# A change to a kernel

A Trainium2 kernel in Tile for eight cores. Each change is traced through the code before it is run; then its result is given, and at the end why.

## The inputs

From the reference program:

~~~python
D_MODEL = 1024
BATCH = 1
SEQ = 256
DEPTH = 2
GRID_W = 64
CTX_LEN = 256
HEAD_DIM = 64
A_HEADS = 8
A_KV_HEADS = 2
A_GROUP = A_HEADS // A_KV_HEADS
B_HEADS = 4
B_V_DIM = 2 * HEAD_DIM
C_GROUPS = 4
C_GROUP_DIM = 128
N_BRANCH = 3
BRANCH_W = 512
A_Q_W = A_HEADS * HEAD_DIM
A_KV_W = A_KV_HEADS * HEAD_DIM
B_QK_W = B_HEADS * 2 * HEAD_DIM
B_V_W = B_HEADS * B_V_DIM
C_W = C_GROUPS * C_GROUP_DIM
GATE_W = N_BRANCH * D_MODEL
IN_W = A_Q_W + 2 * A_KV_W + 2 * B_QK_W + B_V_W + C_W + GATE_W
D_FF = ((8 * D_MODEL // 3 + 127) // 128) * 128
N_MOD = 9
Q_BLOCK = 128
ROPE_THETA = 10000.0
EPS = 1e-6
kernel_name = "hybrid_gqa_diffattn_fourier_macaron_dit"
_drawn_inputs = setup_float32
def setup_float32(seed: int = 0) -> dict:
    key = jax.random.key(0)
    ks = jax.random.split(key, 16)
    f32 = jnp.float32
    d = D_MODEL
    x = jax.random.normal(ks[0], (BATCH, SEQ, d), f32)
    c = jax.random.normal(ks[1], (BATCH, d), f32)
    ctx = jax.random.normal(ks[2], (BATCH, CTX_LEN, d), f32)
    c_ctx = jax.random.normal(ks[3], (d,), f32)
    w_ada = jax.random.normal(ks[4], (DEPTH, d, N_MOD * d), f32) * (0.5 * d ** -0.5)
    b_ada = jax.random.normal(ks[5], (DEPTH, N_MOD * d), f32) * 0.02
    norm_g = 1.0 + 0.05 * jax.random.normal(ks[6], (DEPTH, 3, d), f32)
    ffn_wi = jax.random.normal(ks[7], (DEPTH, 2, d, 2 * D_FF), f32) * d ** -0.5
    ffn_wo = jax.random.normal(ks[8], (DEPTH, 2, D_FF, d), f32) * D_FF ** -0.5
    w_in = jax.random.normal(ks[9], (DEPTH, d, IN_W), f32) * d ** -0.5
    qk_g = 1.0 + 0.05 * jax.random.normal(ks[10], (DEPTH, 4, HEAD_DIM), f32)
    diff_lam = 0.1 * jax.random.normal(ks[11], (DEPTH, 4, HEAD_DIM), f32)
    diff_subln_g = 1.0 + 0.05 * jax.random.normal(ks[12], (DEPTH, B_V_DIM), f32)
    w_branch = jax.random.normal(ks[13], (DEPTH, N_BRANCH, BRANCH_W, d), f32) * BRANCH_W ** -0.5
    w_out = jax.random.normal(ks[14], (DEPTH, d, d), f32) * d ** -0.5
    return {"x": x, "c": c, "ctx": ctx, "c_ctx": c_ctx, "w_ada": w_ada, "b_ada": b_ada,
            "norm_g": norm_g, "ffn_wi": ffn_wi, "ffn_wo": ffn_wo, "w_in": w_in, "qk_g": qk_g,
            "diff_lam": diff_lam, "diff_subln_g": diff_subln_g, "w_branch": w_branch, "w_out": w_out}
def setup_float32(seed=0):
    import zlib
    import numpy as np
    out = dict(_drawn_inputs(seed))
    spreads = {}
    factors = {'norm_g': 2.842, 'qk_g': 8.0, 'diff_lam': 4.433, 'diff_subln_g': 6.854}
    for name, (base, spread) in spreads.items():
        noise = np.random.default_rng([zlib.crc32(name.encode()), seed]).standard_normal(out[name].shape)
        drawn = base * np.exp(spread * noise) if base else spread * noise
        out[name] = __import__('jax').numpy.asarray(drawn.astype(out[name].dtype))
    for name, factor in factors.items():
        out[name] = (out[name] * factor).astype(out[name].dtype)
    return out
def setup_inputs():
    return {k: jnp.asarray(v).astype(jnp.bfloat16) for k, v in setup_float32(0).items()}
~~~

## The kernel

This version passes the check below. Parts that the changes do not touch are left out, as marked.

~~~python
import math
import numpy as np
import concourse.bass as bass
from concourse import mybir
F32 = mybir.dt.float32
F16 = mybir.dt.float16
BF = mybir.dt.bfloat16
I32 = mybir.dt.int32
A = mybir.AluOpType
AF = mybir.ActivationFunctionType
X = mybir.AxisListType.X
G8 = [list(range(8))]
EPS = 1e-6
AX = ("core_a", "core_b", "hbm")
ET = mybir.EngineType
ALL = (ET.PE, ET.Activation, ET.DVE, ET.Pool)
def input_shard_spec():
    return {
        "x": (None, None, AX),
        "ctx": (None, None, AX),
        "c": (None, AX),
        "c_ctx": (AX,),
        "w_ada": (None, AX, None),
        "ffn_wo": (None, None, None, AX),
        "w_branch": (None, None, None, AX),
        "w_out": (None, None, AX),
    }
def kernel(tc, ins, outs):
    nc = tc.nc
    V, S, P, T = nc.vector, nc.scalar, nc.gpsimd, nc.tensor
    pid = nc.partition_id()
    half = pid % 2
    inv = np.power(10000.0, -np.arange(16, dtype=np.float64) / 16)
    tt_ = np.arange(256)
    ang = np.concatenate([(tt_ // 64)[:, None] * inv, (tt_ % 64)[:, None] * inv], -1)
    cosT = np.tile(np.cos(ang).T, (4, 1)).astype(np.float32)
    sinT = np.tile(np.sin(ang).T, (4, 1)).astype(np.float32)
# ... lines 38 to 56 left out
    cs = cs.reshape(2, 128, 2, 256).transpose(1, 0, 2, 3).reshape(128, 1024).astype(np.float16)
    concs = nc.inline_tensor(cs, name="concs")
    dd = np.arange(128)
    td = 2 * np.pi / 128 * np.outer(dd, dd)
    cd = np.stack([np.cos(td), np.sin(td)], 1).reshape(128, 2, 2, 64) / math.sqrt(128.0)
    cd = cd.transpose(2, 0, 1, 3).reshape(2, 128, 128).astype(np.float16)
    concd = nc.inline_tensor(np.ascontiguousarray(cd), name="concd")
    with (
        tc.sbuf_pool(name="wts", bufs=1) as wp,
        tc.sbuf_pool(name="cst", bufs=1) as cp,
        tc.sbuf_pool(name="comm", bufs=1) as mp,
        tc.sbuf_pool(name="work", bufs=2) as kp,
# ... lines 69 to 72 left out
    ):
        def acc(dt=F32, n=512):
            t = ap_.tile([128, n], dt, name="acc", tag="acc")
            return t
        def msc(dt=F32, n=512):
            t = qp.tile([128, n], dt, name="msc", tag="msc")
            return t
        dma = nc.sync.dma_start
        dma2 = nc.scalar.dma_start
        warm = cp.tile([1, 2], F32, name="warm")
        V.memset(warm[:], 0.0)
        S.activation(warm[:], warm[:], AF.Tanh)
        cc_b = cp.tile([2, 128], BF, name="cc_b")
        dma(out=cc_b[0:1, :], in_=ins["c"][:, :])
        dma(out=cc_b[1:2, :], in_=ins["c_ctx"][:].rearrange("(o j) -> o j", o=1))
        wq = []
        WINDOW = [2]
        behind = []
        def wdma(out, in_):
            d = nc.sync.dma_start(out=out, in_=in_)
            if behind:
                tc.add_manual_dep(d.ins, behind.pop().name, mybir.DependencyInfo(mybir.DependencyClass.Sync, mybir.DependencyReason.DATA), reason="after an exchange")
            if len(wq) >= WINDOW[0]:
                tc.add_manual_dep(d.ins, wq[-WINDOW[0]].name, mybir.DependencyInfo(mybir.DependencyClass.Sync, mybir.DependencyReason.DATA), reason="weight window")
            wq.append(d.ins)
        wada = [None, None]
        def load_ada(l, m0, m1):
            if wada[l] is None:
                wada[l] = wp.tile([128, 9216], BF, name="wada", tag="wada")
            for m in range(m0, m1, 2):
                e = min(m + 2, m1)
                wdma(out=wada[l][:, m * 1024:e * 1024], in_=ins["w_ada"][l][:, m * 1024:e * 1024])
        c32 = cp.tile([128, 770], F32, name="c32")
        idb = cp.tile([128, 128], BF, name="idb")
        idh = cp.tile([128, 128], F16, name="idh")
        dma2(out=idb[:], in_=conidb[:, :])
        load_ada(0, 0, 2)
        xin = {}
        for s, nm in (("x", "x"), ("c", "ctx")):
            xin[s] = cp.tile([128, 2, 128], BF, name=f"xin{s}")
            dma2(out=xin[s][:], in_=ins[nm][0].rearrange("(t p) d -> p t d", p=128))
        bn = cp.tile([24, 128], BF, name="bn")
        dma(out=bn[0:16, :], in_=ins["b_ada"][0, 0:2048].rearrange("(m j) -> m j", j=128))
        dma(out=bn[16:24, :], in_=ins["norm_g"][0, 0].rearrange("(m j) -> m j", j=128))
        sm_b = cp.tile([36, 128], BF, name="sm_b")
        lamb = cp.tile([1, 512], BF, name="lamb")
        selt = cp.tile([6, 2, 128], BF, name="selt")
        cst = cp.tile([128, 2, 2, 256], F16, name="cst")
        cdt = cp.tile([128, 128], F16, name="cdt")
        def load_small():
            dma(out=sm_b[0:18, :], in_=ins["b_ada"].rearrange("l (m s j) -> (l m) s j", s=8, j=128)[:, bass.ds(pid, 1), :])
            dma(out=sm_b[18:24, :], in_=ins["norm_g"].rearrange("l k j -> (l k) j")[:, bass.ds(pid * 128, 128)])
            dma(out=sm_b[24:32, 0:64], in_=ins["qk_g"].rearrange("l k j -> (l k) j"))
            dma(out=sm_b[24:32, 64:128], in_=ins["qk_g"].rearrange("l k j -> (l k) j"))
            dma(out=sm_b[32:34, :], in_=ins["diff_subln_g"][:, :])
            dma(out=lamb[:], in_=ins["diff_lam"].rearrange("l k j -> (l k j)").rearrange("(o n) -> o n", o=1))
            dma(out=selt[:].rearrange("p a b -> p (a b)"), in_=consel[:, :])
            wdma(out=c32[:], in_=con32[:, :])
        wi, wo, win, wbA, wbB, wbC, wout = {}, {}, {}, {}, {}, {}, {}
        def load_wi(l, i):
            t = wp.tile([128, 8, 2, 352], BF, name=f"wi{l}{i}", tag="wi", bufs=2)
            for g in range(2):
                for q in range(2):
                    wdma(out=t[:, 4 * q:4 * q + 4, g, :], in_=ins["ffn_wi"][l, i][512 * q:512 * q + 512, bass.ds(pid * 352 + g * 2816, 352)].rearrange("(k p) c -> p k c", p=128))
            wi[l, i] = t
        def load_wo(l, i):
            t = wp.tile([128, 22, 128], BF, name=f"wo{l}{i}", tag="wo", bufs=2)
            v = ins["ffn_wo"][l, i].rearrange("(r j) c -> r j c", r=8)
            for b0, j0, nb in ((0, 0, 8), (8, 128, 8), (16, 256, 6)):
                wdma(out=t[:, b0:b0 + nb, :], in_=v[:, j0:j0 + 16 * nb, :].rearrange("r (a b) c -> r a (b c)", a=16))
            wo[l, i] = t
        def load_win(l, which):
            if l not in win:
                win[l] = wp.tile([128, 8, 1088], BF, name=f"win{l}", tag="win")
            t = win[l]
            c2, c4 = pid // 2, pid // 4
            pieces = [(0, 64, pid * 64), (64, 64, 640 + c4 * 64), (128, 128, 768 + c2 * 128),
                      (256, 128, 1280 + c2 * 128), (384, 128, 1792 + c2 * 128), (512, 128, 2304 + c2 * 128),
                      (640, 64, 512 + c4 * 64)] + [(704 + 128 * i, 128, 2816 + 1024 * i + pid * 128) for i in range(3)]
            for i in which:
                o, n, src = pieces[i]
                for q in range(2 if i in GATES and l else 1):
                    e = 4 if i in GATES and l else 8
                    wdma(out=t[:, e * q:e * q + e, o:o + n], in_=ins["w_in"][l][e * 128 * q:e * 128 * (q + 1), bass.ds(src, n)].rearrange("(k p) c -> p k c", p=128))
        def load_mix(l):
            for d, i, nm in ((wbA, 0, "a"), (wbC, 2, "c")):
                t = wp.tile([128, 4, 128], BF, name=f"wb{nm}{l}", tag=f"wb{nm}")
                wdma(out=t[:], in_=ins["w_branch"][l, i].rearrange("(p k) c -> p k c", k=4))
                d[l] = t
            t = wp.tile([128, 4, 128], BF, name=f"wbb{l}", tag="wbb")
            wdma(out=t[:], in_=ins["w_branch"][l, 1].rearrange("(k p) c -> p k c", p=128))
            wbB[l] = t
            t = wp.tile([128, 8, 128], BF, name=f"wout{l}", tag="wout")
            wdma(out=t[:], in_=ins["w_out"][l].rearrange("(p k) c -> p k c", k=8))
            wout[l] = t
        QKVU, GATES = (3, 6, 2, 0, 1, 4, 5), (7, 8, 9)
        load_wi(0, 0)
        load_small()
        load_ada(0, 2, 5)
        load_wo(0, 0)
        load_win(0, QKVU)
        load_ada(0, 5, 9)
        WINDOW[0] = 1
        load_win(0, GATES)
        dma(out=cst[:].rearrange("p a b c -> p (a b c)"), in_=concs[:, :])
        dma(out=cdt[:], in_=concd[bass.ds(half, 1), :, :].rearrange("o p c -> p (o c)"))
        load_mix(0)
        WINDOW[0] = 1
        load_wi(0, 1)
        load_wo(0, 1)
        load_wi(1, 0)
        load_wo(1, 0)
        def load_rest():
            WINDOW[0] = 2
            load_ada(1, 0, 9)
        def load_last():
            behind.append(last_hs[0])
            load_win(1, QKVU)
            WINDOW[0] = 1
            load_mix(1)
            load_win(1, GATES)
            load_wi(1, 1)
            load_wo(1, 1)
        id32 = c32[:, 0:128]
        cosv, sinv = c32[:, 128:384], c32[:, 384:640]
        rotv, blkv = c32[:, 640:768], c32[:, 768:770]
        wsrc = cp.tile([128, 512], F16, name="wsrc")
        P.memset(wsrc[:], 0.25)
        V.tensor_copy(idh[:], idb[:])
        ones = cp.tile([128, 128], F32, name="ones")
        V.memset(ones[:], 1.0)
        onesb = cp.tile([2, 128], BF, name="onesb")
        V.memset(onesb[:], 1.0)
        roth = cp.tile([128, 128], F16, name="roth")
        wps = fp_.tile([128, 512], F32, name="wps")
        region = {}
        def ordered(*engines):
            if "m" in region:
                region.pop("m").__exit__(None, None, None)
            if engines:
                region["m"] = tc.manual_schedule(engines=set(engines))
                region["m"].__enter__()
        ordered(*ALL)
        def fill(n):
            for _ in range(n):
                T.matmul(wps[:], lhsT=wsrc[:, 0:128], rhs=wsrc[:], start=True, stop=True)
        def rsqrt(x, n, tag):
            y = kp.tile([128, n], F32, name=f"rq_y{tag}")
            t = kp.tile([128, n], F32, name=f"rq_t{tag}")
            V.tensor_scalar(out=y[:].bitcast(I32), in0=x[:].bitcast(I32), scalar1=-0.5, scalar2=float(0x5F3759DF),
                            op0=A.mult, op1=A.add)
            for _ in range(2):
                V.tensor_tensor(out=t[:], in0=y[:], in1=y[:], op=A.mult)
                V.scalar_tensor_tensor(out=t[:], in0=t[:], scalar=-0.5, in1=x[:], op0=A.mult, op1=A.mult)
                V.scalar_tensor_tensor(out=y[:], in0=t[:], scalar=1.5, in1=y[:], op0=A.add, op1=A.mult)
            return y
        fill(6)
        smp = msc(BF, 64)
        T.transpose(smp[:, 0:2], cc_b[:], idb[0:2, 0:2])
        th_ = cp.tile([128, 2], F32, name="c_th")
        S.activation(th_[:], smp[:, 0:2], AF.Tanh, scale=0.5)
        sc = cp.tile([128, 2], F32, name="c_sc")
        V.scalar_tensor_tensor(out=sc[:], in0=th_[:], scalar=1.0, in1=smp[:, 0:2], op0=A.add, op1=A.mult)
        V.tensor_scalar(out=sc[:], in0=sc[:], scalar1=0.5, scalar2=None, op0=A.mult)
        csl = cp.tile([128, 4], F16, name="csl")
        V.tensor_copy(csl[:, 0:2], sc[:])
        V.tensor_tensor(out=csl[:, 2:4], in0=sc[:], in1=csl[:, 0:2], op=A.subtract)
        mods = {}
        acols, gates = {}, {}
        SI = {"x": 0, "c": 1}
        blk = {}
        def block(n, *outs_):
            close()
            blk["ctx"] = tc.collective(replica_groups=G8, shared_outs=list(outs_), sems=n, stream="p")
            blk["cc"] = blk["ctx"].__enter__()
            blk["n"] = 0
        def close():
            if "ctx" in blk:
                blk.pop("ctx").__exit__(None, None, None)
        def send(d, sr, **kw):
            cc = blk["cc"]
            r = cc.sems[blk["n"]]
            blk["n"] += 1
            cc.wait_inc(r, cc.remote_dma_broadcast_einops(d, sr, remote_sem=r, **kw), acquire=[d])
        def gather(d, sr):
            send(d, sr, repeat="R p f -> S p R f")
        nbuf, hbuf = {}, {}
        def nag(l, k, s, tag):
            n = 2 if (l, k) == (0, 1) else 1
            t = mp.tile([128, n, 8, 258], F16, name=f"nag{l}{k}{s}", tag=tag)
            sg = mp.tile([128, 8, 2], F32, name=f"sg{l}{k}{s}")
            nbuf[l, k, s] = (t, sg)
            return [t[:], sg[:]]
        def hidt(key, s, tag, pool=None):
            t = (pool or mp).tile([128, 22, 256], F16, name=f"hid_{tag}{len(hbuf)}", tag=tag)
            hbuf[key] = t
            return t[:]
        sm = cp.tile([128, 34], F32, name="sm")
        def ada_part(l, m0, m1):
            n = m1 - m0
            ps = acc()
            for m in range(n):
                for k in range(8):
                    i = m * 8 + k
                    T.matmul(ps[:, i * 4:i * 4 + 4], lhsT=wada[l][:, ((m0 + m) * 8 + k) * 128:((m0 + m) * 8 + k + 1) * 128],
                             rhs=csl[:], start=True, stop=True)
            hi = cp.tile([128, 72, 2], F32, name="ada_hi", tag="ada_hi")
            pv = ps[:, 0:n * 32].rearrange("p (i f) -> p i f", f=4)
            S.activation(hi[:, 0:n * 8, :], pv[:, :, 0:2], AF.Copy)
            return pv, hi
        def stats(s, sq=None):
            if sq is None:
                sq = kp.tile([128, 256], F32, name=f"sq{s}", tag="tn")
                S.activation(sq[:], h[s][:], AF.Square)
            sp = msc(F32, 2)
            for t in range(2):
                T.matmul(sp[:, t:t + 1], lhsT=sq[:, t * 128:(t + 1) * 128], rhs=ones[:, 0:1], start=True, stop=True)
            st = mp.tile([128, 2], F32, name=f"st{s}")
            S.activation(st[:], sp[:, 0:2], AF.Copy)
            return st
        h, raw, sgs, sts = {}, {}, {}, {}
        for s in "xc":
# ... lines 295 to 297 left out
            h[s] = kp.tile([128, 256], F32, name=f"h{s}")
            V.tensor_copy(h[s][:], tp[:, 0:256])
            hb = mp.tile([128, 256], BF, name=f"hraw{s}", tag=f"nsrc{s}")
            V.tensor_copy(hb[:], tp[:, 0:256])
            raw[s] = (hb, mp.tile([128, 8, 256], BF, name=f"raw{s}", tag=f"hid{s}"))
            sgs[s] = mp.tile([128, 8, 2], F32, name=f"sg{s}0")
        fill(4)
        pv, hi = ada_part(0, 0, 2)
        part = mp.tile([128, 16, 2], F32, name="ada_p0")
        V.tensor_tensor(out=part[:], in0=pv[:, :, 2:4], in1=hi[:, 0:16, :], op=A.add)
        for s in "xc":
            sts[s] = stats(s)
        got = mp.tile([128, 8, 32], F32, name="ada_g0")
# ... lines 311 to 318 left out
        T.transpose(bp[:, 0:24], bn[:], idb[0:24, 0:24])
        bnT = cp.tile([128, 24], F32, name="bnT")
        V.tensor_copy(bnT[:], bp[:, 0:24])
        fill(5)
        nrm = {s: (None, sgs[s]) for s in "xc"}
        rcs = {}
        def rdve(s):
            sg = nrm[s][1]
            ms = kp.tile([128, 2], F32, name=f"ms{s}")
            V.tensor_reduce(out=ms[:], in_=sg[:].rearrange("p r f -> p f r"), axis=X, op=A.add)
            V.tensor_scalar(out=ms[:], in0=ms[:], scalar1=1.0 / 1024, scalar2=EPS, op0=A.mult, op1=A.add)
            y = rsqrt(ms, 2, "n" + s)
            hl = kp.tile([128, 2, 2], BF, name=f"hl{s}")
            V.tensor_copy(hl[:, :, 0], y[:])
            V.tensor_tensor(out=hl[:, :, 1], in0=y[:], in1=hl[:, :, 0], op=A.subtract)
            rcs[s] = hl
        md0 = cp.tile([128, 16, 2], F32, name="md0")
        V.tensor_reduce(out=md0[:].rearrange("p m f -> p (m f)"), in_=got[:].rearrange("p r f -> p f r"), axis=X, op=A.add)
        a0 = cp.tile([128, 8, 2], F32, name="a0")
        def first_norm(s):
            si = SI[s]
            V.tensor_tensor(out=md0[:, :, si], in0=md0[:, :, si], in1=bnT[:, 0:16], op=A.add)
            V.scalar_tensor_tensor(out=a0[:, :, si], in0=md0[:, 8:16, si], scalar=1.0, in1=bnT[:, 16:24], op0=A.add, op1=A.mult)
            dst = mp.tile([128, 1, 8, 258], F16, name=f"nag0{s}", tag=f"nagA{s}")
            V.tensor_copy(dst[:, 0, :, 256:257], md0[:, 0:8, si:si + 1])
            V.tensor_scalar(out=dst[:, 0, :, 257:258], in0=md0[:, 0:8, si:si + 1], scalar1=0.5, scalar2=None, op0=A.mult)
            for k in range(8):
                if s == "c" or k % 3 < 2:
                    V.tensor_scalar(out=dst[:, 0, k, 0:256], in0=raw[s][1][:, k, :], scalar1=a0[:, k, si:si + 1], scalar2=None, op0=A.mult)
                else:
                    S.activation(dst[:, 0, k, 0:256], raw[s][1][:, k, :], AF.Copy, scale=a0[:, k, si:si + 1])
            nrm[s] = (dst, sgs[s])
        first_norm("x")
        rdve("x")
        def ada(l, m0, m1, got):
            n = m1 - m0
            pv, hi = ada_part(l, m0, m1)
            part = mp.tile([128, 8, n, 2], F32, name=f"ada_p{l}{m0}")
            V.tensor_tensor(out=part[:].rearrange("p s m f -> p m s f"),
                            in0=pv[:, :, 2:4].rearrange("p (m s) f -> p m s f", s=8),
                            in1=hi[:, 0:n * 8, :].rearrange("p (m s) f -> p m s f", s=8), op=A.add)
            send(got[:], part[:].rearrange("p s m f -> p s (m f)"), rearrange="R p S f -> S p R f")
            def finish():
                md = cp.tile([128, n, 2], F32, name=f"mod{l}{m0}")
                V.tensor_reduce(out=md[:].rearrange("p m f -> p (m f)"), in_=got[:].rearrange("p r f -> p f r"), axis=X, op=A.add)
                V.tensor_tensor(out=md[:], in0=md[:], in1=sm[:, l * 9 + m0:l * 9 + m1].unsqueeze(2).to_broadcast([128, n, 2]), op=A.add)
                for m in range(n):
                    mods[l, m0 + m] = md[:, m, :]
                for k in range(3):
                    if m0 <= 3 * k + 1 < m1:
                        a = cp.tile([128, 2], F32, name=f"acol{l}{k}")
                        V.tensor_scalar(out=a[:], in0=mods[l, 3 * k + 1], scalar1=1.0, scalar2=sm[:, 18 + l * 3 + k:19 + l * 3 + k],
                                        op0=A.add, op1=A.mult)
                        acols[l, k] = a
                    if m0 <= 3 * k + 2 < m1:
                        g = cp.tile([128, 2], F32, name=f"gate{l}{k}")
                        V.tensor_scalar(out=g[:], in0=mods[l, 3 * k + 2], scalar1=(0.5 if k == 1 else 0.25), scalar2=None, op0=A.mult)
                        gates[l, k] = g
            return finish
        def norm_send(nxt, s):
            l, k = nxt
            si = SI[s]
            n = 2 if (l, k) == (0, 1) else 1
            dst, sg = nbuf[l, k, s]
            a = acols[l, k][:, si:si + 1]
            sh = mods[l, 3 * k][:, si:si + 1]
            src = mp.tile([128, n, 258], F16, name=f"nsrc{s}{n}", tag=f"nsrc{s}")
            V.tensor_copy(src[:, 0, 256:257], sh)
            V.tensor_scalar(out=src[:, 0, 257:258], in0=sh, scalar1=0.5, scalar2=None, op0=A.mult)
            V.tensor_scalar(out=src[:, 0, 0:256], in0=h[s][:], scalar1=a, scalar2=None, op0=A.mult)
            gather(dst[:, 0, :, :], src[:, 0, :])
            sq = kp.tile([128, 256], F32, name=f"sq{s}", tag="tn")
            S.activation(sq[:], h[s][:], AF.Square)
            if n == 2:
                V.scalar_tensor_tensor(out=src[:, 1, 0:256], in0=h[s][:], scalar=a, in1=src[:, 0, 0:256], op0=A.mult, op1=A.subtract)
                V.tensor_tensor(out=src[:, 1, 256:257], in0=sh, in1=src[:, 0, 256:257], op=A.subtract)
                V.memset(src[:, 1, 257:258], 0.0)
                gather(dst[:, 1, :, :], src[:, 1, :])
            nrm[s] = (dst, sg)
            def squares():
                st = stats(s, sq)
                gather(sg[:], st[:])
            return squares
        def rchain(s):
            if s not in rcs:
                rdve(s)
            rc = rcs.pop(s)
            rp = msc(BF, 256)
            for t in range(2):
                T.transpose(rp[0:2, t * 128:(t + 1) * 128], rc[:, t, :], idb[:])
            rrow = op_.tile([2, 256], BF, name=f"rrow{s}")
            S.activation(rrow[:], rp[0:2, 0:256], AF.Copy)
            return rrow
        def rbcast(s, rrow):
            rb = msc(F32, 256)
            T.matmul(rb[:, 0:256], lhsT=onesb[:], rhs=rrow[:], start=True, stop=True)
            R = op_.tile([128, 256], F32, name=f"R{s}")
            S.activation(R[:], rb[:, 0:256], AF.Copy)
            return R
        NB = (8, 8, 6)
        last_hs = [None]
        hids = {}
        def f1_pre(l, i, s, n=1):
            out = []
            for g in range(n):
                p = acc()
                for k in range(8):
                    T.matmul(p[:, 0:258], lhsT=wi[l, i][:, k, g, 0:128], rhs=nrm[s][0][:, 0, k, :], start=k == 0, stop=k == 7)
                out.append(p)
            return out
        def f1(l, i, s, early=False, at={}, pre=None, mid=False):
            dst = nrm[s][0]
            hid = hbuf["f", l, i, s]
            hids[s] = hid
            w = wi[l, i]
            def mm(t, g, inside=None):
                if pre is not None and t == 0 and g < len(pre):
                    return pre[g]
                m = 16 * NB[t]
                p = acc()
                for k in range(8):
                    T.matmul(p[0:m, 0:258], lhsT=w[:, k, g, 128 * t:128 * t + m],
                             rhs=dst[:, 0, k, :], start=k == 0, stop=k == 7)
                    if k == 4 and inside is not None:
                        inside()
                at.get(2 * t + g, lambda: None)()
                return p
            held = {}
            def epi_a(t, pg, pu):
                nb = NB[t]
                m = 16 * nb
                lean = (l, i) != (0, 0)
                bc = kp.tile([128, 3], F32, name=f"fb{s}")
                g1 = kp.tile([128, 256], F32, name="g1")
                V.tensor_tensor(out=g1[0:m, :], in0=pg[0:m, 0:256], in1=R[0:m, :], op=A.mult)
                V.tensor_copy(bc[0:m, 0:2], pg[0:m, 256:258])
                tn = kp.tile([128, 256], F32, name="tn")
                S.activation(tn[0:m, :], g1[0:m, :], AF.Tanh, scale=0.5, bias=bc[0:m, 1:2])
                u1 = kp.tile([128, 256], F32, name="u1")
                V.tensor_tensor(out=u1[0:m, :], in0=pu[0:m, 0:256], in1=R[0:m, :], op=A.mult)
                V.tensor_copy(bc[0:m, 2:3], pu[0:m, 256:257])
                if lean and t == 2:
                    g2 = kp.tile([128, 256], F16, name="g2")
                    S.activation(g2[0:m, :], g1[0:m, :], AF.Identity, bias=bc[0:m, 0:1])
                    v = kp.tile([128, 256], F16, name="gv")
                    held[t] = (m, nb, None, v, g2, u1, g1, bc, tn)
                    return
                u3 = kp.tile([128, 256], F16 if lean else F32, name="u3")
                v = kp.tile([128, 256], F16 if lean else F32, name="gv")
                if lean:
                    g2 = kp.tile([128, 256], F16, name="g2")
                    S.activation(g2[0:m, :], g1[0:m, :], AF.Identity, bias=bc[0:m, 0:1])
                S.activation(u3[0:m, :], u1[0:m, :], AF.Identity, bias=bc[0:m, 2:3])
                held[t] = (m, nb, lean, v, g2 if lean else None, u3, g1, bc, tn)
            def epi_b(t):
                m, nb, lean, v, g2, u3, g1, bc, tn = held.pop(t)
                if lean is None:
                    V.scalar_tensor_tensor(out=v[0:m, :], in0=u3[0:m, :], scalar=bc[0:m, 2:3], in1=g2[0:m, :], op0=A.add, op1=A.mult)
                elif lean:
                    V.tensor_tensor(out=v[0:m, :], in0=g2[0:m, :], in1=u3[0:m, :], op=A.mult)
                else:
                    V.scalar_tensor_tensor(out=v[0:m, :], in0=g1[0:m, :], scalar=bc[0:m, 0:1], in1=u3[0:m, :], op0=A.add, op1=A.mult)
                hs = mp.tile([128, 256], F16, name=f"hsrc{s}", bufs=3)
                last_hs[0] = V.scalar_tensor_tensor(out=hs[0:m, :], in0=tn[0:m, :], scalar=1.0, in1=v[0:m, :], op0=A.add, op1=A.mult).ins
                send(hid[:, 8 * t:8 * t + nb, :], hs[0:m, :], repeat="R (a b) f -> S (R a) b f", sizes={"a": 16})
            if early:
                rrow = rchain(s)
                g0 = mm(0, 0)
                R = rbcast(s, rrow)
                u0 = mm(0, 1)
                epi_a(0, g0, u0)
                g1_ = mm(1, 0)
                u1_ = mm(1, 1)
            elif mid:
                g0 = mm(0, 0)
                u0 = mm(0, 1)
                rrow = rchain(s)
                box = []
                g1_ = mm(1, 0, lambda: box.append(rbcast(s, rrow)))
                R = box[0]
                epi_a(0, g0, u0)
                u1_ = mm(1, 1)
            else:
# ... lines 502 to 506 left out
                R = rbcast(s, rrow)
# ... lines 508 to 515 left out
        def f2(l, i, s, mid=None):
            y = acc()
            for k in range(22):
                T.matmul(y[:, 0:256], lhsT=wo[l, i][:, k, :], rhs=hids[s][:, k, :], start=k == 0, stop=k == 21)
                if k == 8 and mid is not None:
                    mid()
            hn = kp.tile([128, 256], F32, name=f"h{s}")
            V.scalar_tensor_tensor(out=hn[:], in0=y[:, 0:256], scalar=gates[l, 2 * i][:, SI[s]:SI[s] + 1], in1=h[s][:],
                                   op0=A.mult, op1=A.add)
            h[s] = hn
        qkc = {}
        def mix_consts(l):
            g = [sm[:, 24 + l * 4 + j:25 + l * 4 + j] for j in range(4)]
            g8 = cp.tile([128, 2], F32, name=f"g8{l}")
            V.tensor_scalar(out=g8[:, 0:1], in0=g[0], scalar1=0.125, scalar2=None, op0=A.mult)
            V.tensor_scalar(out=g8[:, 1:2], in0=g[2], scalar1=0.125, scalar2=None, op0=A.mult)
            qkc[l] = {0: g8[:, 0:1], 1: g8[:, 1:2], 2: g[3], 3: g[1]}
        nlam = cp.tile([128, 2], F32, name="nlam")
        sublg = cp.tile([128, 2], F32, name="sublg")
        lm = cp.tile([1, 2], F32, name="lm")
        LI = [0.8 - 0.6 * math.exp(-0.3 * l) for l in range(2)]
        def lam_row():
            lp = cp.tile([1, 4, 64], F32, name="lp")
            lv = lamb[:].rearrange("o (a t j) -> o a t j", t=2, j=64)
            V.tensor_tensor(out=lp[:], in0=lv[:, :, 0, :], in1=lv[:, :, 1, :], op=A.mult)
            le = cp.tile([1, 4], F32, name="le")
            V.tensor_reduce(out=le[:], in_=lp[:], axis=X, op=A.add)
            S.activation(le[:], le[:], AF.Exp)
            for l in range(2):
                V.tensor_tensor(out=lm[:, l:l + 1], in0=le[:, 2 * l + 1:2 * l + 2], in1=le[:, 2 * l:2 * l + 1], op=A.subtract)
                V.tensor_scalar(out=lm[:, l:l + 1], in0=lm[:, l:l + 1], scalar1=-LI[l], scalar2=None, op0=A.add)
        def lam_consts():
            lps = msc(F32, 2)
            T.matmul(lps[:, 0:2], lhsT=ones[0:1, :], rhs=lm[:], start=True, stop=True)
            V.tensor_copy(nlam[:], lps[:, 0:2])
            for l in range(2):
                V.tensor_scalar(out=sublg[:, l:l + 1], in0=sm[:, 32 + l:33 + l], scalar1=1.0 - LI[l], scalar2=None, op0=A.mult)
        kall, gate_of = {}, {}
        COLS = {"T0": (0, 128), "T1": (128, 128), "T2": (256, 128), "T3": (384, 128), "T4": (512, 128), "T5": (640, 64),
                "G0": (704, 128), "G1": (832, 128), "G2": (960, 128)}
        HC = {0: (0, 1), 1: (1, 2), 2: (3, 2), 3: (5, 1)}
        def mixer(l, s, kv_only=False, at={}):
# ... lines 558 to 562 left out
            QD = F32 if l == 0 else F16
            off = 0 if s == "c" else 256
            if l not in kall:
                kall[l] = (cp.tile([64, 512], QD, name=f"ka_all{l}", tag="ka_all"), cp.tile([128, 512], QD, name=f"kb_all{l}", tag="kb_all"),
                           cp.tile([128, 4, 64], F16, name="va_nat", tag="va_nat"), cp.tile([128, 4, 128], F16, name="vb_nat", tag="vb_nat"))
            ka_all, kb_all, va_nat, vb_nat = kall[l]
            def mm(nm, two=False, bank=None):
                o, m = COLS[nm]
                p = bank or acc()
                passes = [(0, k) for k in range(8)] + ([(1, k) for k in range(8)] if two else [])
                for j, (hl, k) in enumerate(passes):
                    T.matmul(p[0:m, 0:257], lhsT=w[:, k, o:o + m], rhs=dst[:, hl, k, 0:257],
                             start=j == 0, stop=j == len(passes) - 1)
                return p
            def evac(p, m):
                z1 = kp.tile([128, 256], F32, name="z1", bufs=3)
                V.tensor_tensor(out=z1[0:m, :], in0=p[0:m, 0:256], in1=R[0:m, :], op=A.mult)
                b = kp.tile([128, 2], F32, name="zb", bufs=6)
                V.tensor_copy(b[0:m, 0:1], p[0:m, 256:257])
                return z1, b
            zt, q2s, ras = {}, {}, {}
            def dims(j):
                return (64 if j in (0, 3) else 128, 128 if j == 1 else 256, bass.ds(half * 128, 128) if j == 1 else slice(0, 256))
            def rope_cos(j):
                m, n, sl = dims(j)
                ra = kp.tile([128, 256], F32, name="ra", tag="u1" if two or j > 1 else "g1")
                P.tensor_tensor(out=ra[0:m, 0:n], in0=zt[j][0:m, sl], in1=cosv[0:m, sl], op=A.mult)
                return ra
            qs = msc(F32, 12)
            def qk_epi(p, j, m):
                z1, b = evac(p, 128 if j == 0 else m)
                q2 = kp.tile([128, 256], F32, name="q2", tag="tn")
                S.activation(q2[0:m, :], z1[0:m, :], AF.Square, bias=b[0:m, 0:1])
                z = op_.tile([128, 256], F32 if two else F16, name=f"z{j}{s}")
                V.tensor_scalar(out=z[0:m, :], in0=z1[0:m, :], scalar1=b[0:m, 0:1], scalar2=gc[j][0:m, :], op0=A.add, op1=A.mult)
                zt[j], q2s[j] = z, q2
                return z1, b
            def ss(j, m):
                c0, nh = HC[j]
                for t in range(2):
                    T.matmul(qs[:, t * 6 + c0:t * 6 + c0 + nh], lhsT=q2s[j][0:m, t * 128:(t + 1) * 128], rhs=blkv[0:m, 0:nh],
                             start=True, stop=True)
            def v_sb(z1, b, p0, m):
                v = kp.tile([128, 256], F16, name="vT", bufs=3)
                S.activation(v[p0:p0 + m, :], z1[p0:p0 + m, :], AF.Identity, bias=b[p0:p0 + m, 0:1])
                return v
            def vt(v, p0, m, nat):
                tp = msc(F16, 256)
                for t in range(2):
                    T.transpose(tp[:, t * m:(t + 1) * m], v[p0:p0 + m, t * 128:(t + 1) * 128], idh[p0:p0 + m, p0:p0 + m])
                o = nat[:, off // 128:off // 128 + 2, :].rearrange("p a b -> p (a b)")
                if not kv_only:
                    V.tensor_copy(o, tp[:, 0:2 * m])
                else:
                    S.activation(o, tp[:, 0:2 * m], AF.Copy)
            gt = {}
            def gate(i, late=False, bank=None):
                p = mm(f"G{i}", bank=bank)
                if late:
                    return lambda: gate_epi(i, p)
                gate_epi(i, p)
            def gate_epi(i, p):
                z1, b = evac(p, 128)
                V.tensor_scalar(out=b[:, 1:2], in0=b[:, 0:1], scalar1=0.5, scalar2=None, op0=A.mult)
                g = op_.tile([128, 256], F16, name=f"gate{i}")
                S.activation(g[:], z1[:], AF.Tanh, scale=0.5, bias=b[:, 1:2])
                gt[i] = g
            sb = {}
            def vu():
                z1, b = evac(p3, 128)
                sb["v"] = v_sb(z1, b, 0, 128)
                if not kv_only:
                    z1, b = evac(p4, 128)
                    sb["u"] = op_.tile([128, 256], F16, name="uT")
                    S.activation(sb["u"][:], z1[:], AF.Identity, bias=b[:, 0:1])
# ... lines 638 to 643 left out
            if kv_only:
                R = rbcast(s, rrow)
# ... lines 646 to 656 left out
            else:
# ... lines 658 to 664 left out
                R = rbcast(s, rrow)
# ... lines 666 to 690 left out
            ms = kp.tile([128, 12], F32, name="qms")
# ... lines 692 to 699 left out
            hl = kp.tile([128, 2, 6], BF, name=f"hlq{s}")
            rk = rq[:].rearrange("p (t j) -> p t j", t=2)[:, :, 3:6]
            V.tensor_copy(hl[:, :, 0:3], rk)
            V.tensor_tensor(out=hl[:, :, 3:6], in0=rk, in1=hl[:, :, 0:3], op=A.subtract)
            if two:
                vu()
# ... lines 706 to 710 left out
            rr = op_.tile([6, 256], BF, name=f"qrr{s}")
            S.activation(rr[:], rp[0:6, 0:256], AF.Copy)
            if not kv_only:
                rqb = kp.tile([128, 2], F32, name="rqb")
                V.tensor_copy(rqb[:], rq[:, bass.ds(half * 6 + 1, 2)])
            if not kv_only:
                vt(va_, 64, 64, va_nat)
                vt(sb["v"], 0, 128, vb_nat)
            if not kv_only:
                fp = acc()
                for t in range(2):
                    T.matmul(fp[:, t * 128:(t + 1) * 128], lhsT=ut[:, t * 128:(t + 1) * 128], rhs=cdt[:], start=True, stop=True)
                f1_ = op_.tile([128, 256], F16, name="f1")
                S.activation(f1_[:], fp[:, 0:256], AF.Copy)
            yield
            qa = kp.tile([64, 256], QD, name=f"qa{l}", tag="qa")
            qb = kp.tile([128, 128], QD, name=f"qb{l}", tag="qb")
            def outp(j):
                return {0: qa[:, :], 1: qb[:, :], 2: kb_all[:, off:off + 256], 3: ka_all[:, off:off + 256]}[j]
            def kscale(j, z):
                m = 64 if j == 3 else 128
                rs = msc(F32, 256)
                T.matmul(rs[0:m, 0:256], lhsT=selt[:, j - 2, 0:m], rhs=rr[:], start=True, stop=True)
                V.tensor_tensor(out=outp(j), in0=z[0:m, :], in1=rs[0:m, 0:256], op=A.mult)
            def rope(j):
                m, n, sl = dims(j)
                pr = acc(F32, 256)
                T.matmul(pr[0:m, 0:256], lhsT=(rotv if two else roth)[0:m, 0:m], rhs=zt[j][0:m, :], start=True, stop=True)
                ra = ras[j] if j in ras else rope_cos(j)
                rb = kp.tile([128, 256], F32, name="rb", tag="u3")
                V.tensor_tensor(out=rb[0:m, 0:n], in0=pr[0:m, sl], in1=sinv[0:m, sl], op=A.mult)
                o = outp(j) if j in (0, 1) else ra[0:m, :]
                (V if two else P).tensor_tensor(out=o, in0=ra[0:m, 0:n], in1=rb[0:m, 0:n], op=A.add)
                return ra
# ... lines 745 to 769 left out
            bA, bC, bB = br[:, 0:4, :], br[:, 4:8, :], br[:, 8:12, :].rearrange("p k (a b) -> p (k a) b", a=2)
            def ag(d, src, pat, **kw):
                send(d, src, repeat=pat, **kw)
            yp = acc()
            for j in range(4):
                t, c = j // 2, j % 2
                T.matmul(yp[0:64, 0:256], lhsT=f1_[:, t * 128 + c * 64:t * 128 + c * 64 + 64], rhs=cst[:, t, c, :], start=j == 0, stop=j == 3)
            yC = mp.tile([64, 256], F16, name=f"yC{s}")
            S.activation(yC[:], yp[0:64, 0:256], AF.Copy)
# ... lines 779 to 782 left out
            def top(sp, r):
                nm = kp.tile([128, 2], F32, name="nmx", bufs=4)
                V.tensor_reduce(out=nm[:, 0:1], in_=sp[:, 0:nk], axis=X, op=A.max, negate=True)
                V.tensor_tensor(out=nm[:, 1:2], in0=nm[:, 0:1], in1=r, op=A.mult)
                return nm
            def expo(sp, nm, r):
                p = kp.tile([128, 512], F16, name="pexp", bufs=4)
                sm_ = kp.tile([128, 2], F32, name="psum_", bufs=4)
                S.activation(p[:, 0:nk], sp[:, 0:nk], AF.Exp, bias=nm[:, 1:2], scale=r, accum_out=sm_[:, 0:1])
                return p, sm_
            def ptrans(pn):
                tp = msc(F16, 512)
                for t in range(nt):
                    T.transpose(tp[:, t * 128:(t + 1) * 128], pn[:, t * 128:(t + 1) * 128], idh[:])
                pt = kp.tile([128, 4, 128], F16, name="pT", bufs=3)
                V.tensor_copy(pt[:, 0:nt, :].rearrange("p a b -> p (a b)"), tp[:, 0:nk])
                return pt
# ... lines 800 to 802 left out
            for q, k, r in prs:
                sp = acc()
                T.matmul(sp[:, 0:nk], lhsT=q, rhs=k, start=True, stop=True)
                sps.append(sp)
            for sp, (q, k, r) in zip(sps, prs):
                pes.append(expo(sp, top(sp, r), r))
            dg = kp.tile([128, 2, 128], F16, name="dg")
            (ps0, s0), (ps1, s1) = pes[:2]
# ... lines 811 to 815 left out
            for pe, s_ in pes[2:]:
                V.reciprocal(s_[:, 1:2], s_[:, 0:1])
                pn = kp.tile([128, 512], F16, name="pn", bufs=3)
                V.tensor_scalar(out=pn[:, 0:nk], in0=pe[:, 0:nk], scalar1=s_[:, 1:2], scalar2=None, op0=A.mult)
                pnA.append(pn)
            yield
            tpB = acc()
# ... lines 823 to 825 left out
            pt = kp.tile([128, 4, 128], F16, name="pT", bufs=3)
# ... lines 827 to 830 left out
                V.tensor_copy(ptf[:, 0:256], tpB[:, 0:256])
                S.activation(ptf[:, 256:512], tpB[:, 256:512], AF.Copy)
            ptA0 = ptrans(pnA[0])
            yb = acc()
            for t in range(nt):
                T.matmul(yb[:, 0:128], lhsT=pt[:, t, :], rhs=vb_nat[:, t, :], start=t == 0, stop=t == nt - 1)
            ptA1 = ptrans(pnA[1])
            jk = op_.tile([128, 128], F32, name="jk")
            bs = kp.tile([128, 1], F32, name="bs")
            S.activation(jk[:], yb[:, 0:128], AF.Square, accum_out=bs[:])
            V.tensor_scalar(out=bs[:], in0=bs[:], scalar1=1.0 / 128, scalar2=EPS, op0=A.mult, op1=A.add)
            rb_ = rsqrt(bs, 1, "b")
            yn = kp.tile([128, 128], F16, name="yn")
            V.tensor_scalar(out=yn[:], in0=yb[:, 0:128], scalar1=rb_[:], scalar2=None, op0=A.mult)
            ya = acc()
            for qt, pt in enumerate((ptA0, ptA1)):
                for t in range(nt):
                    T.matmul(ya[0:64, qt * 128:(qt + 1) * 128], lhsT=va_nat[:, t, :], rhs=pt[:, t, :], start=t == 0, stop=t == nt - 1)
            yA = mp.tile([64, 256], F16, name=f"yA{s}")
            S.activation(yA[:], ya[0:64, 0:256], AF.Copy)
            ag(bA, yA[:], "R (a b) f -> S (R a) b f", sizes={"a": 16})
            yield
            tp = msc(F16, 128)
            T.transpose(tp[:, 0:128], yn[:], idh[:])
            yB = mp.tile([128, 128], F16, name=f"yB{s}")
            V.tensor_scalar(out=yB[:], in0=tp[:, 0:128], scalar1=sublg[:, l:l + 1], scalar2=None, op0=A.mult)
            ag(bB, yB[:], "R p f -> S p R f")
            at.get("yB", lambda: None)()
            yield
            mm_ = {}
            def branch(i, wb, bx):
                p = acc()
                for k in range(4):
                    rhs = bx[:, 2 * k:2 * k + 2, :].rearrange("p a b -> p (a b)") if i == 1 else bx[:, k, :]
                    T.matmul(p[:, 0:256], lhsT=wb[:, k, :], rhs=rhs, start=k == 0, stop=k == 3)
                m_ = op_.tile([128, 256], F32, name=f"mg{i}", tag=f"z{i}{s}")
                V.scalar_tensor_tensor(out=m_[:], in0=gt[i][:], scalar=1.0, in1=p[:, 0:256], op0=A.add, op1=A.mult)
                mm_[i] = m_
            branch(2, wbC[l], bC)
            if l == 1:
                fill(1)
            branch(0, wbA[l], bA)
            V.tensor_tensor(out=mm_[2][:], in0=mm_[2][:], in1=mm_[0][:], op=A.add)
            yield
            branch(1, wbB[l], bB)
            mg = mp.tile([128, 256], F16, name=f"mgs{s}")
            V.tensor_tensor(out=mg[:], in0=mm_[2][:], in1=mm_[1][:], op=A.add)
            md = br[:, 12:20, :]
            ag(md, mg[:], "R (a b) f -> S (R a) b f", sizes={"a": 16})
            yield
            y = acc()
            for k in range(8):
                T.matmul(y[:, 0:256], lhsT=wout[l][:, k, :], rhs=md[:, k, :], start=k == 0, stop=k == 7)
            hn = kp.tile([128, 256], F32, name=f"h{s}")
            V.scalar_tensor_tensor(out=hn[:], in0=y[:, 0:256], scalar=gates[l, 1][:, si:si + 1], in1=h[s][:], op0=A.mult, op1=A.add)
            h[s] = hn
        def go(g, n=1):
            for _ in range(n):
                next(g, None)
        got = {k: mp.tile([128, 8, 2 * k[2]], F32, name=f"ada_g{k[0]}{k[1]}") for k in ((0, 2, 3), (0, 5, 4), (1, 0, 2), (1, 2, 7))}
        block(14, hidt(("f", 0, 0, "c"), "c", "hidc"), hidt(("f", 0, 0, "x"), "x", "hidx"), got[0, 2, 3][:], got[0, 5, 4][:],
              *nag(0, 1, "c", "nagBc"), *nag(0, 1, "x", "nagBx"))
        f1(0, 0, "x", mid=True, at={0: lambda: first_norm("c"), 4: lambda: rdve("c")})
        smp = msc(BF, 64)
        T.transpose(smp[:, 0:34], sm_b[0:34, :], idb[0:34, 0:34])
        V.tensor_copy(sm[:], smp[:, 0:34])
        V.tensor_copy(roth[:], rotv)
        fin = ada(0, 2, 5, got[0, 2, 3])
        mix_consts(0)
        mix_consts(1)
        f1(0, 0, "c", early=True)
        fin()
        f2(0, 0, "x")
        st = norm_send((0, 1), "x")
        f2(0, 0, "c", mid=st)
        st = norm_send((0, 1), "c")
        lam_row()
        ordered(ET.PE, ET.Pool)
        x = mixer(0, "x", at={"T2": st})
        go(x, 1)
        lam_consts()
        fin = ada(0, 5, 9, got[0, 5, 4])
        block(18, hidt(("m", 0, "c"), "c", "hidc"), hidt(("m", 0, "x"), "x", "wada", wp), hidt(("f", 0, 1, "x"), "x", "hidx"),
              got[1, 0, 2][:], *nag(0, 2, "c", "nagAc"), *nag(0, 2, "x", "nagAx"), *nag(1, 0, "x", "nagCx"))
        load_rest()
        c = mixer(0, "c")
        go(x, 2)
        go(c, 1)
        go(x, 1)
        fin()
        go(c, 1)
        go(x, 1)
        go(c, 1)
        gate_of["x"](0)
        go(c, 1)
        gate_of["x"](1)
        gate_of["x"](2)
        go(c, 1)
        gate_of["c"](0)
        go(x, 1)
        gate_of["c"](1)
        go(c, 1)
        gate_of["c"](2)
        go(x, 2)
        go(c, 1)
        go(x, 2)
        go(c, 2)
        go(x, 1)
        ordered(*ALL)
        st = norm_send((0, 2), "x")
        fill(2)
        st()
        go(c, 1)
        box = []
        def c_out():
            go(c, 1)
            box.append(norm_send((0, 2), "c"))
        f1(0, 1, "x", at={3: c_out, 4: lambda: box[0]()}, mid=True)
        load_last()
        rdve("c")
        pc = f1_pre(0, 1, "c", 2)
        fin = ada(1, 0, 2, got[1, 0, 2])
        f2(0, 1, "x")
        fin()
        st = norm_send((1, 0), "x")
        fill(2)
        st()
        block(11, hidt(("f", 0, 1, "c"), "c", "hidc"), hidt(("f", 1, 0, "x"), "x", "hidx"), *nag(1, 0, "c", "nagBc"),
              *nag(1, 1, "x", "nagAx"), got[1, 2, 7][:])
        f1(0, 1, "c", early=True, at={4: lambda: rdve("x")}, pre=pc)
        fin = ada(1, 2, 9, got[1, 2, 7])
        f1(1, 0, "x", early=True)
        fin()
        f2(0, 1, "c")
        st = norm_send((1, 0), "c")
        f2(1, 0, "x", mid=st)
        st = norm_send((1, 1), "x")
        pc = f1_pre(1, 0, "c")
        st()
        og = mp.tile([128, 2, 8, 128], BF, name="og", tag="nagBx")
        block(16, hidt(("f", 1, 0, "c"), "c", "hidc"), *nag(1, 1, "c", "nagAc"), hidt(("m", 1, "x"), "x", "wada", wp),
              *nag(1, 2, "x", "nagCx"), hidt(("f", 1, 1, "x"), "x", "hidx"), og[:])
        f1(1, 0, "c", pre=pc, at={4: lambda: rdve("x")})
        late = {}
        hook = {"ms": lambda: rdve("c"), "T4": lambda: late.update({0: gate_of["x"](0, late=True, bank=wps)})}
        x = mixer(1, "x", at=hook)
        go(x, 1)
        f2(1, 0, "c")
        hook["T3"] = norm_send((1, 1), "c")
        go(x, 2)
        c = mixer(1, "c", kv_only=True, at={"R": lambda: late[0]()})
        go(c, 1)
        go(c, 1)
        go(x, 1)
        go(c, 1)
        late[1] = gate_of["x"](1, late=True, bank=wps)
        go(x, 1)
        go(c, 1)
        go(c, 1)
        go(x, 1)
        go(c, 1)
# ... lines 992 to 999 left out
        gd = op_.tile([128, 128], F32, name="gd", tag="z1c")
        V.tensor_scalar(out=gd[:], in0=id32, scalar1=gates[1, 2][:, 0:1], scalar2=None, op0=A.mult)
# ... lines 1002 to 1006 left out
        gB = op_.tile([128, 128], F32, name="gB", tag="z2c")
        S.activation(gB[:], gp[:, 0:128], AF.Copy)
        hN = op_.tile([128, 2, 128], F32, name="hN", tag="z3c")
# ... lines 1010 to 1020 left out
        ho = mp.tile([128, 2, 128], BF, name="ho")
        for t in range(2):
            yg = kp.tile([128, 128], F32, name="yg", tag="g1")
# ... lines 1024 to 1031 left out
~~~

## The check

Each version is built for the chip and then run in the instruction-level simulator with its race detector on. The run must end, and the outputs must be finite and agree with the reference within bounds. A version can fail by a data race, a semaphore race, a deadlock, NaN or inf, wrong values, a read of memory that it has not written, or a refusal by the build. The simulator fills memory that was never written with NaN and refuses most reads of bytes that still belong to an earlier tile. Tile gives a tile its slot at its first write; tiles of one tag take their slots in the order in which the code first writes them, while other ready work may be reordered; a deadlock over slots is found when the kernel is built.

## Change 1, to the kernel above

~~~diff
--- before.py
+++ after.py
@@ -170,18 +170,21 @@
         load_small()
         load_ada(0, 2, 5)
         load_wo(0, 0)
-        load_win(0, QKVU)
-        load_ada(0, 5, 9)
-        WINDOW[0] = 1
-        load_win(0, GATES)
-        dma(out=cst[:].rearrange("p a b c -> p (a b c)"), in_=concs[:, :])
-        dma(out=cdt[:], in_=concd[bass.ds(half, 1), :, :].rearrange("o p c -> p (o c)"))
-        load_mix(0)
-        WINDOW[0] = 1
-        load_wi(0, 1)
-        load_wo(0, 1)
-        load_wi(1, 0)
-        load_wo(1, 0)
+        load_win(0, QKVU[:5])
+        def load_mixer0():
+            behind.append(last_ns[0])
+            load_win(0, QKVU[5:])
+            load_ada(0, 5, 9)
+            WINDOW[0] = 1
+            load_win(0, GATES)
+            wdma(out=cst[:].rearrange("p a b c -> p (a b c)"), in_=concs[:, :])
+            wdma(out=cdt[:], in_=concd[bass.ds(half, 1), :, :].rearrange("o p c -> p (o c)"))
+            load_mix(0)
+            WINDOW[0] = 1
+            load_wi(0, 1)
+            load_wo(0, 1)
+            load_wi(1, 0)
+            load_wo(1, 0)
         def load_rest():
             WINDOW[0] = 2
             load_ada(1, 0, 9)
@@ -390,9 +393,10 @@
             sq = kp.tile([128, 256], F32, name=f"sq{s}", tag="tn")
             S.activation(sq[:], h[s][:], AF.Square)
             if n == 2:
-                V.scalar_tensor_tensor(out=src[:, 1, 0:256], in0=h[s][:], scalar=a, in1=src[:, 0, 0:256], op0=A.mult, op1=A.subtract)
+                lo = V.scalar_tensor_tensor(out=src[:, 1, 0:256], in0=h[s][:], scalar=a, in1=src[:, 0, 0:256], op0=A.mult, op1=A.subtract)
                 V.tensor_tensor(out=src[:, 1, 256:257], in0=sh, in1=src[:, 0, 256:257], op=A.subtract)
                 V.memset(src[:, 1, 257:258], 0.0)
+                last_ns[0] = lo.ins
                 gather(dst[:, 1, :, :], src[:, 1, :])
             nrm[s] = (dst, sg)
             def squares():
@@ -417,6 +421,7 @@
             return R
         NB = (8, 8, 6)
         last_hs = [None]
+        last_ns = [None]
         hids = {}
         def f1_pre(l, i, s, n=1):
             out = []
@@ -902,6 +907,7 @@
         fin()
         f2(0, 0, "x")
         st = norm_send((0, 1), "x")
+        load_mixer0()
         f2(0, 0, "c", mid=st)
         st = norm_send((0, 1), "c")
         lam_row()
@@ -909,12 +915,12 @@
         x = mixer(0, "x", at={"T2": st})
         go(x, 1)
         lam_consts()
+        load_rest()
+        c = mixer(0, "c")
+        go(x, 2)
         fin = ada(0, 5, 9, got[0, 5, 4])
         block(18, hidt(("m", 0, "c"), "c", "hidc"), hidt(("m", 0, "x"), "x", "wada", wp), hidt(("f", 0, 1, "x"), "x", "hidx"),
               got[1, 0, 2][:], *nag(0, 2, "c", "nagAc"), *nag(0, 2, "x", "nagAx"), *nag(1, 0, "x", "nagCx"))
-        load_rest()
-        c = mixer(0, "c")
-        go(x, 2)
         go(c, 1)
         go(x, 1)
         fin()
~~~

### Trace

1. The diff, in order.
   - Hunk 1: `load_win(0, QKVU[:5])` stays early. Pieces 4 and 5, `load_ada(0, 5, 9)`, the gates, `cst`, `cdt`, the mix weights and `wi`/`wo` for (0,1) and (1,0) move into `load_mixer0`. `cst`/`cdt` change from `dma` to `wdma`. Tags: win, wada, wba/wbb/wbc, wout, wi, wo.
   - Hunk 2: `lo` names the low-half instruction, and `last_ns[0] = lo.ins`.
   - Hunk 3: `last_ns = [None]` is defined.
   - Hunk 4: `load_mixer0()` is called after `norm_send((0, 1), "x")`.
   - Hunk 5: `load_rest()`, `c = mixer(0, "c")` and `go(x, 2)` move ahead of `ada(0, 5, 9, ...)` and `block(18, ...)`. Touched: tag wada, the semaphores of blocks 14 and 18.

2. Is `last_ns[0]` set before `behind.append(last_ns[0])`? `norm_send((0, 1), "x")` has n = 2, so the branch assigns it; the next statement is `load_mixer0()`. `last_ns` is defined before any call. The first `wdma` inside pops it and uses `.name`; `lo.ins` has the same form as the `last_hs` value. The edge runs from a DVE instruction to a later DMA. That DVE instruction needs h of x, which comes from `f2(0, 0, "x")`, whose `wo` loads are queued before. No cycle arises here.

3. Do readers precede the moved loads? Pieces 4 and 5 of `win[0]`, the upper columns of `wada[0]`, `cst`, `cdt` and the mix weights are read in `mixer(0, ...)` and `ada(0, 5, 9, ...)`, both called after `load_mixer0()`. `f2(0, 0, ...)` needs `wo[0, 0]`, loaded early, and `gates[0, 0]`, from m = 2 of `load_ada(0, 2, 5)`, also early. `wada[0]` columns 0 to 5119 are loaded early for the first two ada parts. Nothing is read before its writer.

4. Slots of `wi` and `wo`, two each. `wi`: (0,0), (0,1), then (1,0) reuses the slot of (0,0), whose last readers are `f1(0, 0, "c")`, already issued. `wo`: (1,0) reuses (0,0), whose last reader is `f2(0, 0, "c")`, right after `load_mixer0()`. That DMA waits for PE, and PE needs nothing behind it on the sync queue for that `f2`. `WINDOW[0] = 1` only chains each load to its predecessor. This closes.

5. `cst` and `cdt` through `wdma`: same destination and source, one more dependency on the previous weight load. They are tiles of their own tags with one writer, and Tile orders the reads behind it. This closes.

6. Sends in block 14, `block(14, ...)`: `f1(0,0,"x")` 3 (t = 0, 1, 2), `ada(0,2,5)` 1, `f1(0,0,"c")` 3, norm x 2 gathers plus squares 1, norm c the same 3, `ada(0,5,9)` 1. The sum is 14, so every semaphore is used. `go(x, 2)` now runs while block 14 is open. If those two stages reached `ag`, the count would pass 14. The yields in lines 666 to 690 and 706 to 710, and the lines that look up `br`, are left out, so where the second and third stages end is not shown. It is not guessed at.

7. The wada tag. Pool `wp` has bufs=1 and neither `wada` nor `hidt(..., "wada", wp)` gives more, so the tag has one slot. Its users are `wada[0]`, `hid` of ("m",0,"x"), `wada[1]`, `hid` of ("m",1,"x").
   Before the change the code order is: `wada[0]` loaded; `ada(0, 5, 9)` reads it; `block(18, ...)` names the m0x buffer in `shared_outs`; `load_rest()` writes `wada[1]`; `ada(1, ...)` reads that; the block of 16 takes the slot for m1x.
   After the change: `wada[0]`; `load_rest()` writes `wada[1]`; `ada(0, 5, 9)` reads `wada[0]`; `block(18, ...)` names m0x.

8. First question: does the second tile overwrite `wada[0]` before `ada(0, 5, 9)` has read it? A slot is released only after all accessors of its tile, including the matmuls `lhsT=wada[l][...]` traced later. So the first DMA of `load_ada(1, 0, 9)` waits for the matmuls of m = 5 to 8. Those PE instructions come after `go(x, 2)`. Their loads and the mixer's weights sit ahead of `wada[1]` on the sync queue. No stale data is read, and this half alone can proceed: after the ada matmuls, `wada[1]` gets the slot.

9. Second question: when does m0x get the slot? The slot order follows code order of first writes. m0x can be written at the earliest at `block(18, ...)`, and its data comes from `ag(bC, ...)`, `ag(bA, ...)`, `ag(bB, ...)` and `ag(md, ...)` still later. Both lie after the `wdma` into `wada[1]`. So m0x waits for `wada[1]` to be released.
   `wada[1]` is released after its last readers: `ada(1, 0, 2, ...)`, called after `f1(0, 1, "x", ...)`, and `ada(1, 2, 9, ...)`, called after `f1(0, 1, "c", ...)`.

10. Can those reads run before m0x has its slot? PE is under manual order: `ordered(ET.PE, ET.Pool)` covers the mixer stretch and `ordered(*ALL)` what follows. Earlier in PE order are the layer-0 x matmuls `rhs = bx[...]` in `branch` and `rhs=md[:, k, :]`, where `bA`, `bC`, `bB` and `md` are slices of `br`. The lookup of `br` is among lines left out, but the tile made for key ("m", 0, "x") is the mixer's only shared buffer of that layer and stream. Independently of PE order, `ada(1, 2, 9)` needs only `csl` and the weights, so its place comes from the manual order alone, and that order puts it behind the branch matmuls.
    The ring is: m0x slot waits for release of `wada[1]`; release waits for the PE matmuls of `ada(1, 2, 9)`; those sit behind the `branch` matmuls of `mixer(0, "x")` on PE; those wait for data in m0x; writing m0x needs its slot. It closes on itself on every schedule.

11. Could m0x avoid the ring by taking the slot between `wada[0]` and `wada[1]`? That was the old order, made by `block(18, ...)` standing ahead of `load_rest()`. In the new text the write of `wada[1]` stands first, and tiles of one tag keep code order. The one-slot count leaves no second place. The manual order of PE also forbids hoisting the `ada(1, ...)` matmuls.

12. Remaining place: `c = mixer(0, "c")` only creates a generator, so its body starts at `go(c, 1)`, after the block of 18 is open. `fin` of `ada(0, 5, 9)` still runs before the `go(c, 1)` that follows it; `gates[0, 1]` is read only in the last mixer stage. Nothing more is found there.

13. Weighing. The moved loads of `load_mixer0` close. Whether `go(x, 2)` sends too early cannot be read from the printed lines. The inversion on the one-slot wada tag is certain: `wada[1]` is ahead of m0x, yet can only be freed by PE work behind m0x's readers. The forecast is a slot deadlock, found when the kernel is built.

Verdict before the run: it deadlocks (chance of passing: 4 in 100).

### Result

The version deadlocked.

~~~text
concourse.bass_interp.DeadlockException: Deadlock detected!
Tile hid_wada3_1003 (needed by I-1011, InstRemoteDMABroadcastHostgenTriggerAnt from kernel.py::250) is waiting for a slot of tag 'wada' of pool 'wts' (bufs=1); all of that tag's slots are held by wada_854.
Tile rb_1186 (needed by I-1187, InstTensorTensor from kernel.py::746) is waiting for a slot of tag 'u3' of pool 'work' (bufs=2); all of that tag's slots are held by rb_1169, rb_1176.
Tile msc_1196 (needed by I-1197, InstMatmult from kernel.py::738) is waiting for a slot of tag 'msc' (without tag= or offset=, a tile's tag is its name) of pool 'msc' (bufs=2); all of that tag's slots are held by msc_1013, msc_1179.
If the tiles on a line above must be live at the same time, raise bufs= for their tag or give some of them another tag.
Core 0, ins I-1012, InstRegisterAlu from kernel.py::250 deadlocked waiting for instruction I-1011, InstRemoteDMABroadcastHostgenTriggerAnt from kernel.py::250 to start in instruction I-1012
Core 0, ins I-1168, InstTensorTensor from kernel.py::594 deadlocked waiting for instruction I-1012, InstRegisterAlu from kernel.py::250 to start in instruction I-1168
Core 0, ins I-1171, InstTensorTensor from kernel.py::748 deadlocked waiting for instruction I-1168, InstTensorTensor from kernel.py::594 to complete in instruction I-1171
Core 0, ins I-1175, InstTensorTensor from kernel.py::594 deadlocked waiting for instruction I-1168, InstTensorTensor from kernel.py::594 to start in instruction I-1175
Core 0, ins I-1178, InstTensorTensor from kernel.py::748 deadlocked waiting for instruction I-1175, InstTensorTensor from kernel.py::594 to complete in instruction I-1178
Core 0, ins I-1181, InstTensorTensor from kernel.py::739 deadlocked waiting for instruction I-1178, InstTensorTensor from kernel.py::748 to complete in instruction I-1181
[cut]
~~~

## Trying a fix

Step 9 found this fault: `hid_wada3_1003` is its m0x and `wada_854` its `wada[1]`, in the one slot of tag `wada`. Line 250 is `blk["ctx"].__enter__()`, so opening `block(18, ...)` already stalls Pool. The repair must trace `load_rest()` after that block.

~~~diff
--- before.py
+++ after.py
@@ -916,5 +916,4 @@
         go(x, 1)
         lam_consts()
-        load_rest()
         c = mixer(0, "c")
         go(x, 2)
@@ -922,4 +921,5 @@
         block(18, hidt(("m", 0, "c"), "c", "hidc"), hidt(("m", 0, "x"), "x", "wada", wp), hidt(("f", 0, 1, "x"), "x", "hidx"),
               got[1, 0, 2][:], *nag(0, 2, "c", "nagAc"), *nag(0, 2, "x", "nagAx"), *nag(1, 0, "x", "nagCx"))
+        load_rest()
         go(c, 1)
         go(x, 1)
~~~

Tag `wada` again goes from `wada[0]` to m0x to `wada[1]`, and each release has its readers earlier in PE order. The two `rb` and `msc` lines are likely stalls behind Pool and go with it. Block 14 still holds 14 sends, likely, since the build got past tracing `go(x, 2)`. The delayed weight loads or the new order against `block(18, ...)` may hide a second ring or a race. That risk is moderate. Chance of passing: 82 in 100.

The patched version passed the check.

The run confirms that tracing `load_rest()` after `block(18, ...)` ends the deadlock; the patched version was not run on a chip. It cures the fault for the check. It gives up only that hunk's early place for `load_rest()`; the other moves stay. "The repair must trace" is too strong: the message itself names two other ways, a larger `bufs=` for the tag or another tag for one of the tiles. Neither was tried, and whether SBUF has room for the extra buffer is not shown.

## Why change 1 failed

The deciding rule is the check's statement: tiles of one tag are first written in the order in which the code writes them. Opening a block counts here, because its trigger needs slots for the buffers that it lists. Before the change, `block(18, ...)` stood ahead of `load_rest()`, so the shared buffer came between `wada[0]` and `wada[1]`, and its readers stood ahead of the `ada(1, ...)` matmuls.

On a chip. The build stops while the instructions are being ordered, so no program exists and nothing reaches a chip.

The trace in hindsight. Steps 7 to 9 decided it. One clause of step 10 is too narrow: the matmuls of `ada(1, 2, 9)` also write an `acc` tile, so code order within that tag, and not the manual order alone, keeps them behind the `branch` matmuls. Step 10 also places the wait in the `branch` matmuls and relies on the left-out lookup of `br`; the printed stop is earlier, at the trigger that opens the block, with Pool rope work behind it. That earlier link was not traced. The count of 14 in step 6 recounts as 3+1+3+3+3+1. Its open doubt about `go(x, 2)` before `block(18, ...)` is settled for the check by the patched version, which keeps that order and passed.

To carry over. When a load into a one-slot tag is moved across a `block(...)` that lists a shared buffer of the same tag, write out the first-write order of all that tag's tiles and check that no tile's last reader waits, through data, slots or an engine's order, for anything that needs the next tile. The next tile's load may stand ahead of that reader in the code, as `load_rest()` does in the patched version, as long as the reader does not depend on it.
